# A change to a kernel

A Trainium2 kernel in raw Bass. Each change is traced through the code before it is run; then its result is given, and at the end why.

## The inputs

From the reference program:

~~~python
D_MODEL = 1024
BATCH = 1
SEQ = 256
DEPTH = 2
CTX_LEN = 256
GRID_W = 64
EPS = 1e-6
BR_WIDTH = D_MODEL // 2
N_BRANCH = 3
DA_SUB = 64
DA_VDIM = 2 * DA_SUB
DA_HEADS = BR_WIDTH // DA_VDIM
DA_QK = DA_HEADS * 2 * DA_SUB
BLOCK_Q = 128
ROPE_BASE = 10000.0
ROPE_NF = DA_SUB // 4
HY_WIDTH = BR_WIDTH
HY_SHORT = 3
HY_BANDS = 16
HY_EMB = 1 + 2 * HY_BANDS
HY_HIDDEN = 64
HY_TARGET = 1e-2
HY_FAST_DECAY = 0.3
HY_SLOW_DECAY = 1.5
HY_MIN_DECAY = math.log(HY_TARGET) / HY_SLOW_DECAY
HY_MAX_DECAY = math.log(HY_TARGET) / HY_FAST_DECAY
GM_WIDTH = BR_WIDTH
GM_GROUPS = 8
GM_CHUNK = 128
COL_K = 0
COL_V = COL_K + DA_QK
COL_Q = COL_V + BR_WIDTH
COL_GA = COL_Q + DA_QK
COL_HY = COL_GA + BR_WIDTH
COL_GB = COL_HY + 3 * HY_WIDTH
COL_GM = COL_GB + BR_WIDTH
COL_GC = COL_GM + 2 * GM_WIDTH
COL_MG = COL_GC + BR_WIDTH
COL_END = COL_MG + N_BRANCH * D_MODEL
DEPTH_2 = 1
HEAD_DIM = 64
ROPE_DIM = HEAD_DIM // 4
ROPE_THETA = 500000.0
NORM_EPS = 1e-6
ATTN_SCALE = HEAD_DIM ** -0.5
def setup_inputs(seed=0):
    out = dict(first_inputs(seed))
    for name, value in second_inputs(seed + 1).items():
        if name != "x":
            out[name + "_2"] = value
    return out
def setup_inputs(seed=0):
    import zlib
    import numpy as np
    out = dict(_drawn_inputs(seed))
    spreads = {}
    factors = {'ada_b': 2.77,
     'da_lambda': 6.628,
     'da_subln': 5.5,
     'hy_short_b': 3.892,
     'gm_ln_g': 8.0,
     'gm_ln_b': 8.0,
     'gm_bs': 3.044,
     'nsa_q_gain_2': 6.534,
     'nsa_kc_gain_2': 8.0,
     'nsa_ks_gain_2': 8.0,
     'nsa_kw_gain_2': 8.0,
     'nsa_pe_k_2': 8.0,
     'nsa_pe_v_2': 3.997,
     'moba_q_gain_2': 6.482,
     'moba_k_gain_2': 7.4,
     'g_ple_2': 3.849}
    for name, (base, spread) in spreads.items():
        noise = np.random.default_rng([zlib.crc32(name.encode()), seed]).standard_normal(out[name].shape)
        drawn = base * np.exp(spread * noise) if base else spread * noise
        out[name] = __import__('jax').numpy.asarray(drawn.astype(out[name].dtype))
    for name, factor in factors.items():
        out[name] = (out[name] * factor).astype(out[name].dtype)
    return out
~~~

## The kernel

This version passes the check below. Parts that the changes do not touch are left out, as marked.

~~~python
import math
from contextlib import ExitStack, contextmanager
import numpy as np
import concourse.bass as bass
from concourse import mybir
F32 = mybir.dt.float32
F32R = mybir.dt.float32r
I32 = mybir.dt.int32
ACT = mybir.ActivationFunctionType
ALU = mybir.AluOpType
AXX = mybir.AxisListType.X
P = 128
D = 1024
KT = D // P
TOK = 256
ALL = 2 * TOK
BR = 512
BT = BR // P
HEADS = 4
DEPTH = 2
# ... lines 21 to 26 left out
NCMP = 15
NEG = -1e30
TWO_PI = 2.0 * math.pi
# ... lines 30 to 32 left out
def pi_parts():
    parts, rest = [], TWO_PI
    for _ in range(3):
        scale = 2.0 ** (8 - math.ceil(math.log2(rest)))
        part = math.floor(rest * scale) / scale
# ... lines 38 to 40 left out
class Count:
    def __init__(self, sem):
        self.sem, self.off, self.sym = sem, 0, None
    def value(self, k=0):
        v = self.off + k
        return v if self.sym is None else self.sym + v
class Line:
    def __init__(self, eng, sem):
        self.eng, self.count = eng, Count(sem)
    def mark(self, ins):
        ins.then_inc(self.count.sem, 1)
        self.count.off += 1
        return (self.count, self.count.value())
    def wait(self, *marks):
        for m in marks:
            if m is not None:
                self.eng.wait_ge(m[0].sem, m[1])
    def last(self):
        return (self.count, self.count.value())
    def settle(self):
        self.eng.wait_ge(self.count.sem, self.count.value())
class Program:
    def __init__(self, nc, ctx, ins, out):
        self.nc, self.ctx, self.ins, self.out = nc, ctx, ins, out
        self.act = Line(nc.scalar, self.sem("act"))
        self.dve = Line(nc.vector, self.sem("dve"))
        self.pe = Line(nc.tensor, self.sem("pe"))
        self.hi = Count(self.sem("tile_hi"))
        self.lo = Count(self.sem("tile_lo"))
        self.used = Count(self.sem("tile_used"))
        self.free = Count(self.sem("bank_free"))
        self.arrived = [self.sem(f"tile_arrived{r}") for r in range(RAW)]
# ... lines 73 to 78 stand in the diff
        self.raw = sb("raw", [P, RAW, 1024])
        self.whi = sb("whi", [P, SPLIT, 1024], F32R)
        self.wlo = sb("wlo", [P, SPLIT, 1024], F32R)
        self.x = sb("x", [P, KT, ALL])
        self.hhi = sb("hhi", [P, KT, ALL], F32R)
        self.hlo = sb("hlo", [P, KT, ALL], F32R)
        at = nc.sbuf_base
        self.arena = sb("arena", [P, 24, ALL])
        self.arena_r = nc.alloc_sbuf_tensor_at("arena_r", [P, 24, ALL], F32R, offset=at)
# ... lines 88 to 94 stand in the diff
        return self.ctx.enter_context(self.nc.semaphore(name))
    def sb(self, name, shape, dt=F32):
        return self.ctx.enter_context(self.nc.sbuf_tensor(name, shape, dt))
    def load(self, name, dst=None, src=None, dt=F32, eng=None):
        src = self.ins[name] if src is None else src
        if dst is None:
            dst = self.sb(name + "_sb", list(src.shape), dt)[:]
        s = self.sem("in_" + name)
        (eng or self.nc.scalar).dma_start(dst, src).then_inc(s, 16)
        self.loads[name] = (dst, s)
        return dst
    def need(self, line, *names):
        for n in names:
            line.eng.wait_ge(self.loads[n][1], 16)
    @contextmanager
    def roll(self, n, **step):
        counts = {"act": self.act.count, "dve": self.dve.count, "pe": self.pe.count, "tile": self.used, "bank": self.free}
        start = {k: c.off for k, c in counts.items()}
        hi0, split0 = self.hi.off, self.split_at
        assert step["tile"] % SPLIT == 0 and step.get("bank", 0) % 4 == 0
        eng = (mybir.EngineType.PE, mybir.EngineType.Activation, mybir.EngineType.DVE)
        with self.nc.Fori(0, n, 1, engines=eng) as i:
            for k, c in counts.items():
                c.sym = i * step.get(k, 0) if step.get(k, 0) else None
            self.sym_tile = i * step["tile"]
            self.turns = n
            yield i
        for k, c in counts.items():
            assert c.off == start[k] + step.get(k, 0), (k, c.off - start[k], step.get(k, 0))
            c.off = start[k] + n * step.get(k, 0)
            c.sym = None
        self.split_at = split0 + n * step["tile"]
# ... lines 127 to 132 stand in the diff
            sp.dma_start(self.raw[:, r, :], w[r]).then_inc(self.arrived[r], 16)
# ... lines 134 to 141 left out
    def split(self):
# ... lines 143 to 149 left out
        if t >= SPLIT:
            act.wait_ge(self.used.sem, self.plus(t - SPLIT + 1))
        act.activation(self.whi[:, s, :], self.raw[:, r, :], ACT.Copy).then_inc(self.hi.sem, 1)
        dve.wait_ge(self.hi.sem, self.plus(t + 1))
        dve.tensor_tensor(self.wlo[:, s, :], self.raw[:, r, :], self.whi[:, s, :].bitcast(F32), ALU.subtract).then_inc(self.lo.sem, 1)
    def tile(self, products):
        self.split()
        t = self.used.off
        self.nc.tensor.wait_ge(self.lo.sem, self.plus(t + 1))
        s = t % SPLIT
        last = products(self.whi[:, s, :], self.wlo[:, s, :])
        last.then_inc(self.used.sem, 1)
        self.used.off += 1
        return (self.used, self.used.value())
    def bank(self):
        e = self.free.off
        if e >= 4:
            self.nc.tensor.wait_ge(self.free.sem, self.free.value(-3))
        return self.G[e % 4]
    def release(self, ins):
        ins.then_inc(self.free.sem, 1)
        self.free.off += 1
        return (self.free, self.free.value())
    def three(self, out, w_hi, w_lo, r_hi, r_lo, first, last):
        mm = self.nc.tensor.matmul
        mm(out, w_lo, r_hi, start=first, stop=False)
        mm(out, w_hi, r_lo, start=False, stop=False)
        return mm(out, w_hi, r_hi, start=False, stop=last)
    def feature_tile(self, n, rhs=None, col=0, nk=KT, bank=None):
        r_hi, r_lo = rhs or (self.hhi, self.hlo)
        def products(hi, lo):
            for k in range(nk):
                c = slice(col + k * P, col + (k + 1) * P)
# ... lines 183 to 202 stand in the diff
        self.dve.wait(a)
        return self.dve.mark(self.nc.vector.scalar_tensor_tensor(lo, src, scale, hi.bitcast(F32), ALU.mult, ALU.subtract))
    def rms(self, src, n, tiles, dst, waits):
        nc, bank = self.nc, self.M[0]
# ... lines 207 to 209 left out
        done = [None, None]
        for k in range(tiles):
            self.act.wait(done[k % 2])
# ... lines 213 to 216 left out
    def rsqrt(self, dst, src, mark, bias=None):
        p = dst.shape[0]
        self.act.wait(mark)
        a = self.act.mark(self.nc.scalar.activation(dst, src, ACT.Sqrt, bias=(self.eps if bias is None else bias)[0:p, :]))
        self.dve.wait(a)
        return self.dve.mark(self.nc.vector.reciprocal(dst, dst))
    def sine(self, dst, arg, tmp, mark, p, big=False, shift=0.0):
        v, dve = self.nc.vector, self.dve
        k = tmp
        parts = pi_parts()
# ... lines 227 to 242 left out
    def constants(self):
        nc, dve = self.nc, self.nc.vector
        self.mean_all = self.sb("mean_all", [P, P])[:]
        self.ident = self.loads["ident"][0]
        self.mean_128 = self.sb("mean_128", [P, P])[:]
        self.ones = self.sb("ones", [P, 1])[:]
        self.eps = self.sb("eps", [P, 1])[:]
        self.zero = self.sb("zero", [P, 1])[:]
        for ap, v in ((self.mean_all, 1.0 / D), (self.mean_128, 1.0 / P), (self.ones, 1.0), (self.eps, EPS), (self.zero, 0.0)):
            self.dve.mark(dve.memset(ap, v))
        self.const = self.dve.last()
        for line in (self.act, self.pe, self.dve):
            line.wait(self.const)
    def condition(self):
        nc = self.nc
        self.chi = self.sb("chi", [P, KT, 2], F32R)
        self.clo = self.sb("clo", [P, KT, 2], F32R)
        c = self.loads["cond"][0]
        th = self.sb("c_tanh", [P, KT, 2])[:]
        self.need(self.act, "cond")
        self.need(self.dve, "cond")
        a = self.act.mark(nc.scalar.activation(th, c, ACT.Tanh, scale=0.5))
        self.dve.wait(a)
# ... lines 266 to 286 stand in the diff
        def bc(name, n):
            return self.loads[name][0].unsqueeze(2).broadcast_to([P, n, 2])
        dve.mark(v.tensor_tensor(self.mod[:], self.mod[:], bc(f"ada_b{l}", 24), ALU.add))
# ... lines 290 to 293 left out
    def pre_norm(self, mod_mark, x_mark):
# ... lines 295 to 299 left out
        done = [None, None]
        for k in range(KT):
            t = self.tmp[:, 3 + k % 2, :]
            self.dve.wait(done[k % 2])
# ... lines 304 to 329 left out
    def rope(self, ap, n, cos, sin, perm, mark, bank, tmp):
        nc, v, dve = self.nc, self.nc.vector, self.dve
        self.pe.wait(mark)
        p = self.pe.mark(nc.tensor.matmul(bank[:, 0:n], perm, ap, start=True, stop=True))
        dve.wait(p)
        dve.mark(v.tensor_tensor(tmp[:, 0:n], bank[:, 0:n], sin, ALU.mult))
# ... lines 336 to 404 stand in the diff
        names = [f"hy_{n}{l}" for n in ("w1", "b1", "w2", "b2", "w3", "freq")]
        w3_at = self.y[0:64, 4:6, :].rearrange("p a n -> p (a n)")
        self.load(f"hy_w3{l}", w3_at, eng=nc.gpsimd)
        self.load(f"hy_decay{l}", self.y[:, 6:8, :], self.ins["hy_decay"], eng=nc.gpsimd)
        for line in (pe, dve):
# ... lines 410 to 417 left out
        for s, (w, b, kk) in enumerate(((w1, b1, 33), (w2, b2, 64))):
            pe.wait(m)
            p = pe.mark(nc.tensor.matmul(self.M[0][0:64, 0:TOK], w, src, start=True, stop=True))
# ... lines 421 to 426 stand in the diff
        for c, dst in ((0, f), (1, b)):
            for t in range(2):
# ... lines 429 to 434 stand in the diff
        act.wait(dve.last())
        pe.wait(dve.last())
# ... lines 437 to 442 stand in the diff
                p = nc.tensor.matmul(self.M[0][:, c:c + 1], sq[:, n, c * P:(c + 1) * P], self.ones, start=(n == 0), stop=(n == 3))
        p = pe.mark(p)
        m = self.rsqrt(self.hy_rs[:], self.M[0][:, 0:BT], p, self.zero)
# ... lines 446 to 452 stand in the diff
                for t in range(2):
                    p = nc.tensor.matmul(bank[:, :], dft[:, t, part * TOK + ft * P:part * TOK + (ft + 1) * P], src[:, t, :], start=(t == 0), stop=(t == 1))
                p = pe.mark(p)
                act.wait(p)
                act.mark(nc.scalar.activation(dst[:, ft, :], bank[:, :], ACT.Copy))
        return act.last(), dve.last()
# ... lines 459 to 465 stand in the diff
        self.need(pe, "idft", "ident")
        idft, dft = self.loads["idft"][0], self.loads["dft"][0]
# ... lines 468 to 475 stand in the diff
                for c in range(BT):
                    o = s * TOK + t * P
                    p = nc.tensor.transpose(b[:, c * P:(c + 1) * P], hy[:, 4 + c, o:o + P], self.ident)
# ... lines 479 to 487 stand in the diff
                re, im = self.M[2 * ft], self.M[2 * ft + 1]
                for part, b in ((0, re), (1, im)):
# ... lines 490 to 497 left out
                dve.mark(v.tensor_tensor(spec[:, 2 + ft, :], re[:, :], self.kim[:, ft, :], ALU.mult))
                dve.settle()
# ... lines 500 to 506 stand in the diff
                for k in range(4):
                    p = nc.tensor.matmul(b[:, 0:TOK], spec[:, k, c * P:(c + 1) * P], idft[:, k, :], start=(k == 0), stop=(k == 3))
# ... lines 509 to 512 left out
                dve.settle()
# ... lines 514 to 520 stand in the diff
        self.need(dve, f"ln_g{l}", f"ln_b{l}", f"gm_bs{l}")
# ... lines 522 to 528 stand in the diff
            dve.mark(v.bn_stats(st[:, 8:14], x))
            dve.settle()
            dve.mark(v.bn_aggr(st[:, 14:16], st[:, 8:14]))
            m = self.rsqrt(st[:, 16:17], st[:, 15:16], dve.last())
            dve.wait(m)
            dve.mark(v.tensor_scalar(x, x, st[:, 14:15], st[:, 16:17], ALU.subtract, ALU.mult))
            dve.settle()
            dve.mark(v.tensor_tensor(x, x, g, ALU.mult))
# ... lines 537 to 542 stand in the diff
        for t in range(ntt):
            for j in range(BT):
# ... lines 545 to 549 left out
                dve.wait(tm_read[j])
# ... lines 551 to 556 stand in the diff
        nc, v, dve, act = self.nc, self.nc.vector, self.dve, self.act
        dve.mark(v.memset(self.y[:, 0:KT, 0:n], 0.0))
        dve.settle()
        with self.roll(branches, tile=12, bank=8, act=8, dve=8) as i:
            rhs = gated(i)
            for pair in range(4):
                def terms(hi, lo):
                    for o in range(2):
                        nc.tensor.wait_ge(self.free.sem, self.free.value(o - 3))
# ... lines 566 to 571 left out
                for o in range(2):
# ... lines 573 to 576 left out
                    th = self.tmp[:, e % 2, 0:n]
                    act.eng.wait_ge(self.free.sem, self.free.value(-1))
                    a = act.mark(nc.scalar.activation(th, sel[:, 0:n], ACT.Tanh, scale=0.5))
                    dve.wait(a)
                    dve.mark(v.scalar_tensor_tensor(th, th, 1.0, self.G[e][:, 0:n], ALU.add, ALU.mult))
                    dve.settle()
# ... lines 583 to 588 stand in the diff
    n = TOK if last else ALL
    mod_mark = p.modulation(l)
# ... lines 591 to 687 stand in the diff
    return gated, n
def block1_out(p, n, m_mark, x_mark):
# ... lines 690 to 702 left out
    dve.wait(m, (p.free, p.free.value()))
# ... lines 704 to 712 left out
def second_norm(p, gain, x_mark):
# ... lines 714 to 719 left out
    done = [None, None]
    for k in range(KT):
        t = p.tmp[:, 3 + k % 2, 0:TOK]
        dve.wait(done[k % 2])
# ... lines 724 to 726 left out
def compress(p, z, which, X, xh, xl, hid):
# ... lines 728 to 741 left out
    banks = [p.M[1], p.M[2]]
    for g in range(4):
        def products(hi, lo):
            for q in range(4):
                jj = 4 * g + q
                for o in range(2):
                    c = slice(q * 256 + o * P, q * 256 + (o + 1) * P)
                    r = p.three(banks[o][:, 0:2 * NCMP], hi[:, c], lo[:, c], xh[:, jj, :], xl[:, jj, :], jj == 0, jj == 15)
            return r
# ... lines 751 to 753 left out
    th = p.tmp[:, 1, 0:4 * NCMP].rearrange("p (o n) -> p o n", o=2)
# ... lines 755 to 760 left out
def block2(p, x_mark):
    nc, v, dve, act, pe = p.nc, p.nc.vector, p.dve, p.act, p.pe
    pool = nc.gpsimd
    pool.wait_ge(x_mark[0].sem, x_mark[1])
# ... lines 765 to 771 left out
    dve.wait(x_mark)
    act.wait(x_mark)
    pe.wait(x_mark)
# ... lines 775 to 788 left out
    with p.roll(4, tile=4, bank=4) as i:
        for j in range(4):
            b = p.bank()
            u = p.tile(p.feature_tile(TOK, bank=b))
            act.wait(u)
# ... lines 794 to 811 stand in the diff
    hid = p.sb("cmp_hid", [P, 2, 2 * NCMP])[:]
    act.wait(z_mark)
# ... lines 814 to 842 left out
    tiles = [0, 1, 2, 3, 6, 7] + list(range(8, 16))
    pe.wait(act.last())
    done = [None, None]
    for n, zt in enumerate(tiles):
        act.wait(done[n % 2])
# ... lines 848 to 870 left out
    st = p.stat
    banks_read = None
    for i in range(2):
        nk = P * (i + 1)
        q_ = slice(i * P, (i + 1) * P)
        for j in range(4):
# ... lines 877 to 886 left out
            for ab in range(2):
                two, one = p.M[2 * ab], p.M[2 * ab + 1]
# ... lines 889 to 968 left out
    def ffn_pair(f):
# ... lines 970 to 974 left out
        act.eng.wait_ge(p.free.sem, p.free.value(-1))
        th = p.tmp[:, e % 2, 0:TOK]
# ... lines 977 to 986 left out
    with p.roll(5, tile=8, bank=4, act=8, dve=8) as i:
# ... lines 988 to 991 left out
    last = (p.free, p.free.value())
    pe.wait(last)
    out_banks = p.G + p.M
    def down(k, first, final):
        def products(hi, lo):
            for o in range(KT):
                c = slice(o * P, (o + 1) * P)
                m = p.three(out_banks[o][:, 0:TOK], hi[:, c], lo[:, c], ah[:, k, :], al[:, k, :], first, final)
            return m
# ... lines 1001 to 1003 left out
    with p.roll(4, tile=4) as i:
# ... lines 1005 to 1024 left out
    dve.wait((p.free, p.free.value()))
    outs = []
    for g in range(2):
        def products(hi, lo):
            for o in range(4):
                for k in range(2):
                    c = slice((o * 2 + k) * P, (o * 2 + k + 1) * P)
                    t = slice(k * TOK, (k + 1) * TOK)
                    m = p.three(p.M[o][:, 0:TOK], hi[:, c], lo[:, c], ph[:, t], pl[:, t], k == 0, k == 1)
            return m
# ... lines 1035 to 1043 left out
        nc.sync.wait_ge(outs[-1][0].sem, outs[-1][1])
# ... lines 1045 to 1051 left out
def program(nc, ins, out):
    with ExitStack() as ctx:
        p = Program(nc, ctx, ins, out)
        p.stored = p.sem("stored")
# ... lines 1056 to 1066 left out
        for line in (p.act, p.dve, p.pe):
            p.need(line, "x", "ctx")
# ... lines 1069 to 1074 stand in the diff
            m = p.merge(3, n, gated)
            x_mark = block1_out(p, n, m, x_mark)
            for line in (p.act, p.dve, p.pe):
                line.wait(x_mark)
        block2(p, x_mark)
        assert p.used.off == TILES, (p.used.off, TILES)
def _columns(w):
    k, n = w.shape
    return w.reshape(k // P, P, n // P, P).transpose(2, 1, 0, 3).reshape(n // P, P, k)
# ... lines 1084 to 1090 left out
def _layout(i):
    tiles = []
    def merged(ws, gates):
        for w, g in zip(ws, gates):
            b, s = _columns(w), _columns(g)
# ... lines 1096 to 1111 stand in the diff
    w = i["w_in_2"][0]
    order = [h for j in range(4) for h in (j, 4 + j)]
# ... lines 1114 to 1129 left out
    tiles.append(np.stack([g, u], axis=1).reshape(2 * FT, P, D))
# ... lines 1131 to 1202 left out
def kernel(**inputs):
# ... lines 1204 to 1207 left out
    ins = {n: nc.dram_tensor(f"in_{n}", x.shape, mybir.dt.from_np(x.dtype), kind="ExternalInput").ap() for n, x in arrays.items()}
# ... lines 1209 to 1213 left out
~~~

## The check

Each version is built for the chip and then run in the instruction-level simulator with its race detector on. The run must end, and the outputs must be finite and agree with the reference within bounds. A version can fail by a data race, a semaphore race, a deadlock, NaN or inf, wrong values, a read of memory that it has not written, or a refusal by the build. The simulator fills memory that was never written with NaN and refuses most reads of bytes that still belong to an earlier tile.

## Change 1, to the kernel above

~~~diff
--- before.py
+++ after.py
@@ -73,6 +73,7 @@
         self.split_at = 0
         self.sym_tile = None
         self.loads = {}
+        self.fillers = []
         self.G = [ctx.enter_context(nc.psum_tensor(f"gemm_bank{i}", [P, 512], F32)) for i in range(4)]
         self.M = [ctx.enter_context(nc.psum_tensor(f"misc_bank{i}", [P, 512], F32)) for i in range(4)]
         sb = self.sb
@@ -88,7 +89,7 @@
         self.y = sb("y", [P, 12, ALL])
         self.tmp = sb("tmp", [P, 5, ALL])
         self.kre, self.kim = self.y[:, 8:10, :], self.y[:, 10:12, :]
-        self.wt = self.arena[:, 12:14, :].rearrange("p a (b q) -> p (a b) q", q=TOK)
+        self.wt = self.y[:, 4:6, :].rearrange("p a (b q) -> p (a b) q", q=TOK)
         self.stat = sb("stat", [P, 40])
         self.hy_rs = sb("hy_rs", [P, BT])
     def sem(self, name):
@@ -127,6 +128,10 @@
         self.sym_tile = None
     def plus(self, v):
         return v if self.sym_tile is None else self.sym_tile + v
+    def fill(self, n=1):
+        while n and self.fillers:
+            self.fillers.pop(0)()
+            n -= 1
     def stream(self):
         sp, w, s_lo = self.nc.sync, self.ins["stream"], self.lo.sem
         for r in range(RAW):
@@ -183,20 +188,37 @@
                 m = self.three(bank[:, 0:n], hi[:, c], lo[:, c], r_hi[:, k, 0:n], r_lo[:, k, 0:n], k == 0, k == nk - 1)
             return m
         return products
-    def token_tiles(self, banks, ntt, width, first_k, last_k, k0):
-        def products(hi, lo):
-            for kk in range(2):
-                k = k0 + kk
-                for j in range(ntt):
-                    tk = slice(j * P, (j + 1) * P)
-                    c = slice(kk * 512, kk * 512 + width)
-                    m = self.three(banks[j][:, 0:width], self.hhi[:, k, tk], self.hlo[:, k, tk], hi[:, c], lo[:, c], k == 0, k == KT - 1)
-            return m
-        return products
-    def token_gemm(self, ntt, width=512):
-        for g in range(4):
-            u = self.tile(self.token_tiles(self.M, ntt, width, 0, 0, 2 * g))
-        return u
+    def token_gemm(self, ntt, evacuate, width=512):
+        banks = []
+        def one(g):
+            def run():
+                if g == 0:
+                    for j in range(ntt):
+                        self.nc.tensor.wait_ge(self.free.sem, self.free.value(j - 3))
+                        banks.append(self.G[(self.free.off + j) % 4])
+                def products(hi, lo):
+                    for kk in range(2):
+                        k = 2 * g + kk
+                        c = slice(kk * 512, kk * 512 + width)
+                        for j in range(ntt):
+                            tk = slice(j * P, (j + 1) * P)
+                            m = self.three(banks[j][:, 0:width], self.hhi[:, k, tk], self.hlo[:, k, tk], hi[:, c], lo[:, c], k == 0, k == KT - 1)
+                    return m
+                u = self.tile(products)
+                if g == 3:
+                    self.act.wait(u)
+                    for j in range(ntt):
+                        self.release(evacuate(j, banks[j]))
+            return run
+        return [one(g) for g in range(4)]
+    def feature_gemm(self, tiles, n, evacuate):
+        def one(j):
+            def run():
+                b = self.bank()
+                u = self.tile(self.feature_tile(n, bank=b))
+                self.release(evacuate(j, b, u))
+            return run
+        return [one(j) for j in range(tiles)]
     def halves(self, hi, lo, src, scale=1.0, waits=()):
         self.act.wait(*waits)
         a = self.act.mark(self.nc.scalar.activation(hi, src, ACT.Copy, scale=scale))
@@ -266,21 +288,44 @@
         d = self.dve.mark(nc.vector.scalar_tensor_tensor(th, th, 1.0, c, ALU.add, ALU.mult))
         self.dve.settle()
         self.cond_mark = self.halves(self.chi[:], self.clo[:], th, 0.5, (d,))
-        self.mod = self.sb("mod", [P, 24, 2])
+        self.mods = [self.sb(f"mod{l}", [P, 24, 2]) for l in range(DEPTH)]
         self.A = self.sb("modA", [P, KT, 2])
+    def modulation_gemm(self, l, rows):
+        nc, act, pe, dve = self.nc, self.act, self.pe, self.dve
+        banks = []
+        def one(c, k):
+            def run():
+                if k == 0:
+                    if c == 0:
+                        pe.wait(self.cond_mark)
+                    banks.clear()
+                    for j in range(2):
+                        if self.free.off + j >= 4:
+                            nc.tensor.wait_ge(self.free.sem, self.free.value(j - 3))
+                        banks.append(self.G[(self.free.off + j) % 4])
+                def products(hi, lo):
+                    for j in range(2):
+                        m = self.three(banks[j][0:2, :], self.chi[:, k, :], self.clo[:, k, :], hi[:, j * 512:(j + 1) * 512], lo[:, j * 512:(j + 1) * 512], k == 0, k == KT - 1)
+                    return m
+                u = self.tile(products)
+                if k == KT - 1:
+                    act.wait(u)
+                    if c:
+                        act.wait(self.turned)
+                    for j in range(2):
+                        done = self.release(nc.scalar.activation(rows[:, j, :], banks[j][0:2, :], ACT.Copy))
+                    b = self.bank()
+                    pe.wait(done)
+                    for m in range(8):
+                        t = nc.tensor.transpose(b[:, 2 * m:2 * m + 2], rows[:, m // 4, (m % 4) * P:(m % 4 + 1) * P], self.ident[0:2, 0:2])
+                    self.turned = pe.mark(t)
+                    dve.wait(self.turned)
+                    self.release(nc.vector.tensor_copy(self.mods[l][:, 8 * c:8 * c + 8, :], b[:, 0:16].rearrange("p (m s) -> p m s", s=2)))
+            return run
+        return [one(c, k) for c in range(3) for k in range(KT)]
     def modulation(self, l):
         nc = self.nc
-        self.pe.wait(self.cond_mark)
-        def one(m):
-            b = self.bank()
-            u = self.tile(self.feature_tile(2, (self.chi, self.clo), bank=b))
-            self.dve.wait(u)
-            self.release(nc.vector.tensor_copy(self.mod[:, m, :], b[:, 0:2]))
-        for m in range(8):
-            one(m)
-        with self.roll(4, tile=4, bank=4) as i:
-            for j in range(4):
-                one(i * 4 + (8 + j))
+        self.mod = self.mods[l]
         self.need(self.dve, f"ada_b{l}", f"norm_pre{l}", f"norm_post{l}")
         v, dve = nc.vector, self.dve
         self.dve.wait((self.free, self.free.value()))
@@ -336,69 +381,87 @@
         dve.mark(v.tensor_tensor(ap, ap, cos, ALU.mult))
         dve.settle()
         return dve.mark(v.tensor_tensor(ap, ap, tmp[:, 0:n], ALU.add))
-    def diff_attention(self, l, q_off, k_off, nkeys, Kt, Qt, V, neg_lam, marks):
+    def diff_attention(self, l, parts, Kt, Qt, V, neg_lam, marks):
         nc, v, dve, act, pe = self.nc, self.nc.vector, self.dve, self.act, self.pe
         st = self.stat
-        nkt = nkeys // P
-        j0 = k_off // P
+        S = (self.M[0], self.M[1])
+        units = [(part, h, i) for part in parts for h in range(HEADS) for i in range(2)]
         pe.wait(*marks)
         dve.wait(*marks)
-        pv_done = None
-        out_done = None
-        for h in range(HEADS):
-            wt_marks = []
-            for i in range(2):
-                S = [self.M[0], self.M[1]]
-                q = slice(q_off + i * P, q_off + (i + 1) * P)
-                for m in range(2):
-                    r = slice(m * 64, (m + 1) * 64)
-                    pe.mark(nc.tensor.matmul(S[m][:, 0:nkeys], Qt[r, h, q], Kt[r, h, k_off:k_off + nkeys], start=True, stop=True))
-                    dve.wait(pe.last())
-                    dve.mark(v.tensor_reduce(st[:, m:m + 1], S[m][:, 0:nkeys], AXX, ALU.max, negate=True))
-                dve.settle()
-                d = dve.mark(v.tensor_scalar(st[:, 2:4], st[:, 0:2], 0.125, None, ALU.mult))
-                act.wait(d)
-                for m in range(2):
-                    a = act.mark(nc.scalar.activation(self.tmp[:, m, 0:nkeys], S[m][:, 0:nkeys], ACT.Exp, bias=st[:, 2 + m:3 + m], scale=0.125, accum_out=st[:, 4 + m:5 + m]))
-                dve.wait(a)
-                dve.mark(v.reciprocal(st[:, 6:8], st[:, 4:6]))
-                dve.settle()
-                dve.mark(v.tensor_tensor(st[:, 7:8], st[:, 7:8], neg_lam, ALU.mult))
-                dve.mark(v.tensor_scalar(self.tmp[:, 0, 0:nkeys], self.tmp[:, 0, 0:nkeys], st[:, 6:7], None, ALU.mult))
-                dve.settle()
-                w = self.tmp[:, 2, 0:nkeys]
-                d = dve.mark(v.scalar_tensor_tensor(w, self.tmp[:, 1, 0:nkeys], st[:, 7:8], self.tmp[:, 0, 0:nkeys], ALU.mult, ALU.add))
-                pe.wait(d)
-                if wt_marks:
-                    pe.wait(wt_marks[-1])
-                for kt in range(nkt):
-                    p = nc.tensor.transpose(self.M[2][:, kt * P:(kt + 1) * P], w[:, kt * P:(kt + 1) * P], self.ident)
-                p = pe.mark(p)
-                act.wait(p)
-                if i == 0 and pv_done:
-                    act.wait(pv_done)
-                wt_marks.append(act.mark(nc.scalar.activation(
-                    self.wt[:, 0:nkt, i * P:(i + 1) * P], self.M[2][:, 0:nkeys].rearrange("p (k q) -> p k q", k=nkt), ACT.Copy)))
-            pe.wait(*wt_marks)
-            pe.wait(out_done)
+        w_read = [None, None]
+        wt_copied, pv_done, out_done, exp_done = [], [None], [None], [None]
+        def scores(u):
+            (q_off, k_off, nkeys), h, i = units[u]
+            q = slice(q_off + i * P, q_off + (i + 1) * P)
+            pe.wait(exp_done[0])
+            for m in range(2):
+                r = slice(m * 64, (m + 1) * 64)
+                p = pe.mark(nc.tensor.matmul(S[m][:, 0:nkeys], Qt[r, h, q], Kt[r, h, k_off:k_off + nkeys], start=True, stop=True))
+            return p
+        def softmax(u, s_mark):
+            nkeys = units[u][0][2]
+            c = 10 * (u % 2)
+            dve.wait(s_mark)
+            for m in range(2):
+                dve.mark(v.tensor_reduce(st[:, c + m:c + m + 1], S[m][:, 0:nkeys], AXX, ALU.max, negate=True))
+            dve.settle()
+            act.wait(dve.mark(v.tensor_scalar(st[:, c + 2:c + 4], st[:, c:c + 2], 0.125, None, ALU.mult)))
+            for m in range(2):
+                exp_done[0] = act.mark(nc.scalar.activation(self.tmp[:, m, 0:nkeys], S[m][:, 0:nkeys], ACT.Exp, bias=st[:, c + 2 + m:c + 3 + m], scale=0.125, accum_out=st[:, c + 4 + m:c + 5 + m]))
+        def weights(u):
+            nkeys = units[u][0][2]
+            c = 10 * (u % 2)
+            dve.wait(exp_done[0])
+            dve.mark(v.reciprocal(st[:, c + 6:c + 8], st[:, c + 4:c + 6]))
+            dve.settle()
+            dve.mark(v.tensor_tensor(st[:, c + 7:c + 8], st[:, c + 7:c + 8], neg_lam, ALU.mult))
+            dve.mark(v.tensor_scalar(self.tmp[:, 0, 0:nkeys], self.tmp[:, 0, 0:nkeys], st[:, c + 6:c + 7], None, ALU.mult))
+            dve.settle()
+            dve.wait(w_read[0])
+            return dve.mark(v.scalar_tensor_tensor(self.tmp[:, 2, 0:nkeys], self.tmp[:, 1, 0:nkeys], st[:, c + 7:c + 8], self.tmp[:, 0, 0:nkeys], ALU.mult, ALU.add))
+        def values(u, w_mark):
+            (q_off, k_off, nkeys), h, i = units[u]
+            nkt = nkeys // P
+            pe.wait(w_mark, *wt_copied[-1:])
             for kt in range(nkt):
-                p = nc.tensor.matmul(self.M[3][:, 0:TOK], V[:, j0 + kt, h * P:(h + 1) * P], self.wt[:, kt, :], start=(kt == 0), stop=(kt == nkt - 1))
-            pv_done = pe.mark(p)
-            dve.wait(pv_done)
-            out_done = dve.mark(v.tensor_copy(self.y[:, h, q_off:q_off + TOK], self.M[3][:, 0:TOK]))
+                p = nc.tensor.transpose(self.M[2][:, kt * P:(kt + 1) * P], self.tmp[:, 2, kt * P:(kt + 1) * P], self.ident)
+            w_read[0] = pe.mark(p)
+            act.wait(w_read[0], pv_done[0])
+            wt_copied.append(act.mark(nc.scalar.activation(
+                self.wt[:, 0:nkt, i * P:(i + 1) * P], self.M[2][:, 0:nkeys].rearrange("p (k q) -> p k q", k=nkt), ACT.Copy)))
+            if i == 0:
+                return
+            pe.wait(wt_copied[-1], out_done[0])
+            for kt in range(nkt):
+                p = nc.tensor.matmul(self.M[3][:, 0:TOK], V[:, k_off // P + kt, h * P:(h + 1) * P], self.wt[:, kt, :], start=(kt == 0), stop=(kt == nkt - 1))
+            pv_done[0] = pe.mark(p)
+            act.wait(pv_done[0])
+            out_done[0] = act.mark(nc.scalar.activation(self.y[:, h, q_off:q_off + TOK], self.M[3][:, 0:TOK], ACT.Copy))
+        softmax(0, scores(0))
+        for u in range(len(units)):
+            w = weights(u)
+            self.fill()
+            if u + 1 < len(units):
+                softmax(u + 1, scores(u + 1))
+            values(u, w)
+        self.fill(2)
         self.need(dve, f"subln{l}")
         init = 0.8 - 0.6 * math.exp(-0.3 * l)
+        n = len(parts) * TOK
+        scratch = [None, None]
+        act.settle()
+        act.wait(dve.last())
         for h in range(HEADS):
-            yh = self.y[:, h, q_off:q_off + TOK]
-            act.wait(out_done, dve.last())
-            a = act.mark(nc.scalar.activation(self.tmp[:, 0, 0:TOK], yh, ACT.Square))
+            yh, sq, r, b = self.y[:, h, 0:n], self.tmp[:, h % 2, 0:n], self.tmp[:, 2 + h % 2, 0:n], self.M[h % 2]
+            act.wait(scratch[h % 2])
+            a = act.mark(nc.scalar.activation(sq, yh, ACT.Square))
             pe.wait(a)
-            p = pe.mark(nc.tensor.matmul(self.M[0][:, 0:TOK], self.mean_128, self.tmp[:, 0, 0:TOK], start=True, stop=True))
-            m = self.rsqrt(self.tmp[:, 1, 0:TOK], self.M[0][:, 0:TOK], p)
-            dve.wait(m)
-            dve.mark(v.tensor_tensor(yh, yh, self.tmp[:, 1, 0:TOK], ALU.mult))
-            dve.settle()
-            dve.mark(v.tensor_scalar(yh, yh, self.loads[f"subln{l}"][0], 1.0 - init, ALU.mult, ALU.mult))
+            p = pe.mark(nc.tensor.matmul(b[:, 0:n], self.mean_128, sq, start=True, stop=True))
+            m = self.rsqrt(r, b[:, 0:n], p)
+            dve.settle()
+            dve.mark(v.scalar_tensor_tensor(yh, yh, self.loads[f"subln{l}"][0], r, ALU.mult, ALU.mult))
+            dve.settle()
+            scratch[h % 2] = dve.mark(v.tensor_scalar(yh, yh, 1.0 - init, None, ALU.mult))
         return dve.last()
     def hyena_filter(self, l):
         nc, v, dve, act, pe = self.nc, self.nc.vector, self.dve, self.act, self.pe
@@ -421,6 +484,7 @@
             dve.wait(p)
             dve.mark(v.tensor_scalar(arg, self.M[0][0:64, 0:TOK], b, fr[:, s:s + 1], ALU.add, ALU.mult))
             m = self.sine(hid, arg, k, dve.last(), 64)
+            self.fill(2)
             src = hid
         pe.wait(m)
         f, b = self.arena[:, 0:2, :], self.arena[:, 2:4, :]
@@ -429,6 +493,7 @@
                 p = pe.mark(nc.tensor.matmul(self.M[2 * c + t][:, :], hid[:, t * P:(t + 1) * P], w3[:, c * BR:(c + 1) * BR], start=True, stop=True))
                 dve.wait(p)
                 dve.mark(v.tensor_tensor(dst[:, t, :], self.M[2 * c + t][:, :], decay[:, t, :], ALU.mult))
+        self.fill(2)
         dve.settle()
         dve.mark(v.memset(b[0:1, 0, :], 0.0))
         dve.settle()
@@ -437,6 +502,7 @@
         sq = self.arena[:, 4:8, :]
         for n in range(4):
             a = act.mark(nc.scalar.activation(sq[:, n, :], self.arena[:, n, :], ACT.Square))
+        self.fill(2)
         pe.wait(a)
         for c in range(BT):
             for n in range(4):
@@ -446,7 +512,8 @@
         s, d = self.arena[:, 8:10, :], self.arena[:, 10:12, :]
         dve.mark(v.tensor_tensor(s, f, b, ALU.add))
         dve.mark(v.tensor_tensor(d, f, b, ALU.subtract))
-        pe.wait(dve.last())
+        self.fill(2)
+        pe.wait(dve.last(), m)
         for part, src, dst in ((0, s, self.kre), (1, d, self.kim)):
             for ft in range(2):
                 bank = self.M[(2 * part + ft) % 4]
@@ -459,7 +526,7 @@
     def hyena_conv(self, l, seqs, marks):
         nc, v, dve, act, pe = self.nc, self.nc.vector, self.dve, self.act, self.pe
         n = seqs * TOK
-        hy = self.arena[:, 12:24, :]
+        hy = self.arena[:, 0:12, :]
         for line in (dve, act, pe):
             line.wait(*marks)
         self.need(dve, f"hy_bias{l}")
@@ -468,8 +535,7 @@
         for c in range(BT):
             dve.mark(v.tensor_tensor(hy[:, 4 + c, 0:n], hy[:, 4 + c, 0:n], hy[:, 8 + c, 0:n], ALU.mult))
         pe.wait(dve.last())
-        ut = self.arena[:, 8:12, :]
-        prev = None
+        ut = self.arena[:, 12:16, :]
         for s in range(seqs):
             for t in range(2):
                 b = self.M[(2 * s + t) % 4]
@@ -479,9 +545,11 @@
                 p = pe.mark(p)
                 act.wait(p)
                 act.mark(nc.scalar.activation(ut[:, 2 * s + t, :], b[:, :], ACT.Copy))
-        pe.wait(act.last())
+        uts = act.last()
+        self.fill()
+        pe.wait(uts)
         for s in range(seqs):
-            spec = self.arena[:, 0:4, :]
+            spec = hy[:, 8:12, :]
             inv_done = None if s == 0 else pe.last()
             dve.wait(inv_done)
             for ft in range(2):
@@ -500,7 +568,9 @@
                 dve.mark(v.tensor_tensor(spec[:, ft, :], spec[:, ft, :], t0, ALU.subtract))
                 dve.mark(v.tensor_tensor(spec[:, 2 + ft, :], spec[:, 2 + ft, :], t1, ALU.add))
                 dve.settle()
-            pe.wait(dve.last())
+            specs = dve.last()
+            self.fill(1 if s == 0 and seqs > 1 else 2)
+            pe.wait(specs)
             o = slice(s * TOK, (s + 1) * TOK)
             for c in range(BT):
                 b = self.M[c]
@@ -514,7 +584,9 @@
                 dve.mark(v.scalar_tensor_tensor(yb, hy[:, 4 + c, o], self.loads[f"hy_bias{l}"][0][:, c:c + 1], yb, ALU.mult, ALU.add))
                 dve.settle()
                 dve.mark(v.tensor_tensor(yb, yb, hy[:, c, o], ALU.mult))
-            pe.wait(dve.last())
+            ybs = dve.last()
+            self.fill()
+            pe.wait(ybs)
         return dve.last()
     def gmlp(self, l, ntt, marks):
         nc, v, dve, act, pe = self.nc, self.nc.vector, self.dve, self.act, self.pe
@@ -522,7 +594,7 @@
         self.need(pe, f"gm_ws{l}")
         g, b_, ws, bs = (self.loads[f"{n}{l}"][0] for n in ("ln_g", "ln_b", "gm_ws", "gm_bs"))
         dve.wait(*marks)
-        u, vt = self.arena[:, 0:4, :], self.arena[:, 4:8, :]
+        u, vt = self.arena[:, 16:20, :], self.arena[:, 20:24, :]
         for t in range(ntt):
             x = vt[:, t, :]
             st = self.stat
@@ -537,6 +609,7 @@
             dve.settle()
             dve.mark(v.tensor_tensor(x, x, b_, ALU.add))
             dve.settle()
+            self.fill(2)
         pe.wait(dve.last())
         freed = [None] * 4
         tm_read = [None] * 4
@@ -551,6 +624,8 @@
                 dve.mark(v.tensor_tensor(tm[0:64, :], b[0:64, 0:P], bs[0:64, j, :], ALU.add))
                 freed[j] = dve.mark(v.tensor_tensor(tm[64:P, :], b[64:P, P:2 * P], bs[64:P, j, :], ALU.add))
                 dve.settle()
+                if j == 3:
+                    self.fill(2)
                 tm_read[j] = dve.mark(v.tensor_tensor(self.y[:, 8 + j, t * P:(t + 1) * P], tm, u[:, j, t * P:(t + 1) * P], ALU.mult))
         return dve.last()
     def merge(self, branches, n, gated):
@@ -583,6 +658,37 @@
                     acc = self.y[:, 2 * pair + o, 0:n]
                     self.release(v.tensor_tensor(acc, acc, th, ALU.add))
         return (self.free, self.free.value())
+def short_conv(p, l, n):
+    nc, v, dve, act = p.nc, p.nc.vector, p.dve, p.act
+    sw, seqs = p.loads[f"hy_sw{l}"][0], n // TOK
+    def evacuate(m, b, u):
+        act.wait(u)
+        o = p.arena[:, m, 0:n]
+        a = act.mark(nc.scalar.activation(o, b[:, 0:n], ACT.Identity, bias=sw[:, m, 3:4], scale=sw[:, m, 1:2]))
+        dve.wait(a)
+        o3 = o.rearrange("p (s t) -> p s t", s=seqs)
+        b3 = b[:, 0:n].rearrange("p (s t) -> p s t", s=seqs)
+        dve.mark(v.scalar_tensor_tensor(o3[:, :, 1:TOK], b3[:, :, 0:TOK - 1], sw[:, m, 0:1], o3[:, :, 1:TOK], ALU.mult, ALU.add))
+        dve.settle()
+        return v.scalar_tensor_tensor(o3[:, :, 0:TOK - 1], b3[:, :, 1:TOK], sw[:, m, 2:3], o3[:, :, 0:TOK - 1], ALU.mult, ALU.add)
+    return evacuate
+def gate_tile(p, n, slot, yt, j):
+    nc, v, dve, act = p.nc, p.nc.vector, p.dve, p.act
+    b = p.bank()
+    u = p.tile(p.feature_tile(n, bank=b))
+    act.wait(u)
+    th = p.tmp[:, 3 + j % 2, 0:n]
+    act.eng.wait_ge(p.free.sem, p.free.value(-1))
+    a = act.mark(nc.scalar.activation(th, b[:, 0:n], ACT.Tanh, scale=0.5))
+    dve.wait(a)
+    dve.mark(v.scalar_tensor_tensor(th, th, 1.0, b[:, 0:n], ALU.add, ALU.mult))
+    dve.settle()
+    d = dve.mark(v.tensor_tensor(th, th, yt, ALU.mult))
+    act.wait(d)
+    hi, lo = p.arena_r[:, slot, 0:n], p.arena_r[:, slot + 4, 0:n]
+    a = act.mark(nc.scalar.activation(hi, th, ACT.Copy, scale=0.5))
+    dve.wait(a)
+    p.release(v.scalar_tensor_tensor(lo, th, 0.5, hi.bitcast(F32), ALU.mult, ALU.subtract))
 def block1_layer(p, l, x_mark):
     nc, v, dve, act, pe = p.nc, p.nc.vector, p.dve, p.act, p.pe
     last = l == DEPTH - 1
@@ -591,97 +697,65 @@
     neg_lam = p.lam(l)
     h_mark = p.pre_norm(mod_mark, x_mark)
     pe.wait(h_mark)
-    K, Q, V = p.arena[:, 0:4, :], p.arena[:, 4:8, :], p.arena[:, 8:12, :]
-    for dst, width in ((K, ALL), (Q, n)):
-        for j in range(4):
-            b = p.bank()
-            u = p.tile(p.feature_tile(width, bank=b))
+    K, Q, V = p.arena[:, 12:16, :], p.arena[:, 16:20, :], p.arena[:, 20:24, :]
+    def copy_to(dst, width):
+        def evacuate(j, b, u):
             act.wait(u)
-            p.release(nc.scalar.activation(dst[:, j, 0:width], b[:, 0:width], ACT.Copy))
-    kq = (p.free, p.free.value())
-    u = p.token_gemm(4)
-    act.wait(u)
-    for j in range(4):
-        v_mark = act.mark(nc.scalar.activation(V[:, j, :], p.M[j][:, :], ACT.Copy))
+            return nc.scalar.activation(dst[:, j, 0:width], b[:, 0:width], ACT.Copy)
+        return evacuate
+    p.fillers += p.feature_gemm(4, ALL, copy_to(K, ALL)) + p.feature_gemm(4, n, copy_to(Q, n))
+    p.fillers += p.token_gemm(4, lambda j, b: nc.scalar.activation(V[:, j, :], b[:, :], ACT.Copy))
+    nc.gpsimd.wait_ge(x_mark[0].sem, x_mark[1])
+    p.fill()
+    filter_marks = p.hyena_filter(l)
+    p.fill(12)
+    kqv = (p.free, p.free.value())
     p.need(dve, "rope")
     p.need(pe, "rope", "perm1", "ident")
-    dve.wait(kq, v_mark)
-    pe.wait(v_mark)
+    dve.wait(kqv)
+    pe.wait(kqv, *filter_marks)
+    act.wait(*filter_marks)
+    p.need(act, f"hy_sw{l}")
+    p.need(dve, f"hy_sw{l}")
+    p.fillers += p.feature_gemm(12, n, short_conv(p, l, n))
     rope = p.loads["rope"][0]
     bank_read = [None] * 4
     for j in range(8):
         T = (K, Q)[j // 4]
         pe.wait(bank_read[j % 4])
-        m = bank_read[j % 4] = p.rope(T[:, j % 4, 0:TOK], TOK, rope[:, 0, :], rope[:, 1, :], p.loads["perm1"][0], kq if j < 4 else kq, p.M[j % 4], p.tmp[:, j % 2, :])
-    a = p.diff_attention(l, 0, 0, ALL, K, Q, V, neg_lam, (m,))
+        m = bank_read[j % 4] = p.rope(T[:, j % 4, 0:TOK], TOK, rope[:, 0, :], rope[:, 1, :], p.loads["perm1"][0], kqv, p.M[j % 4], p.tmp[:, j % 2, :])
+    parts = [(0, 0, ALL)] if last else [(0, 0, ALL), (TOK, TOK, TOK)]
+    a = p.diff_attention(l, parts, K, Q, V, neg_lam, (m,))
+    p.fill(12)
+    hy_mark = (p.free, p.free.value())
+    gu, vt = p.arena[:, 16:20, :], p.arena[:, 20:24, :]
+    ntt = n // P
+    def gelu_to(j, b, u):
+        act.wait(u)
+        return nc.scalar.activation(gu[:, j, 0:n], b[:, 0:n], ACT.Gelu)
+    p.fillers += p.feature_gemm(4, n, gelu_to)
+    p.fillers += p.token_gemm(ntt, lambda j, b: nc.scalar.activation(vt[:, j, :], b[:, :], ACT.Gelu))
+    b_mark = p.hyena_conv(l, seqs=n // TOK, marks=(a, hy_mark) + filter_marks)
+    nc.gpsimd.wait_ge(b_mark[0].sem, b_mark[1])
+    p.load(f"ln_g{l}", p.arena[:, 8, :], eng=nc.gpsimd)
+    p.load(f"ln_b{l}", p.arena[:, 9, :], eng=nc.gpsimd)
+    p.load(f"gm_ws{l}", p.arena[:, 10:12, :].rearrange("p a (g q) -> p (a g) q", q=P), eng=nc.gpsimd)
+    p.load(f"gm_bs{l}", p.arena[:, 12, :].rearrange("p (j q) -> p j q", q=P), eng=nc.gpsimd)
+    p.fill(8)
+    gm = (p.free, p.free.value())
+    act.wait(b_mark)
+    dve.wait(b_mark)
+    p.fillers += [(lambda j=j: gate_tile(p, n, j, p.y[:, j, 0:n], j)) for j in range(4)]
     if not last:
-        a = p.diff_attention(l, TOK, TOK, TOK, K, Q, V, neg_lam, (a, m))
-    pe.wait(a)
-    act.wait(a)
-    dve.wait(a)
-    nc.gpsimd.wait_ge(a[0].sem, a[1])
-    f_act, f_dve = p.hyena_filter(l)
-    p.need(act, f"hy_sw{l}")
-    p.need(dve, f"hy_sw{l}")
-    sw = p.loads[f"hy_sw{l}"][0]
-    hy = p.arena[:, 12:24, :]
-    seqs = n // TOK
-    dve_step = 2
-    with p.roll(3, tile=4, bank=4, act=4, dve=4) as i:
-        for j in range(4):
-            m = i * 4 + j
-            b = p.bank()
-            u = p.tile(p.feature_tile(n, bank=b))
-            act.wait(u)
-            o = hy[:, m, 0:n]
-            a = act.mark(nc.scalar.activation(o, b[:, 0:n], ACT.Identity, bias=sw[:, m, 3:4], scale=sw[:, m, 1:2]))
-            dve.wait(a)
-            o3 = o.rearrange("p (s t) -> p s t", s=seqs)
-            b3 = b[:, 0:n].rearrange("p (s t) -> p s t", s=seqs)
-            dve.mark(v.scalar_tensor_tensor(o3[:, :, 1:TOK], b3[:, :, 0:TOK - 1], sw[:, m, 0:1], o3[:, :, 1:TOK], ALU.mult, ALU.add))
-            dve.settle()
-            p.release(v.scalar_tensor_tensor(o3[:, :, 0:TOK - 1], b3[:, :, 1:TOK], sw[:, m, 2:3], o3[:, :, 0:TOK - 1], ALU.mult, ALU.add))
-    b_mark = p.hyena_conv(l, seqs, ((p.free, p.free.value()), f_act, f_dve))
-    for line in (pe, act, dve):
-        line.wait(b_mark)
-    nc.gpsimd.wait_ge(b_mark[0].sem, b_mark[1])
-    p.load(f"ln_g{l}", p.arena[:, 12, :], eng=nc.gpsimd)
-    p.load(f"ln_b{l}", p.arena[:, 13, :], eng=nc.gpsimd)
-    p.load(f"gm_ws{l}", p.arena[:, 14:16, :].rearrange("p a (g q) -> p (a g) q", q=P), eng=nc.gpsimd)
-    p.load(f"gm_bs{l}", p.arena[:, 16, :].rearrange("p (j q) -> p j q", q=P), eng=nc.gpsimd)
-    gu = p.arena[:, 0:4, :]
-    for j in range(4):
-        b = p.bank()
-        u = p.tile(p.feature_tile(n, bank=b))
-        act.wait(u)
-        p.release(nc.scalar.activation(gu[:, j, 0:n], b[:, 0:n], ACT.Gelu))
-    ntt = n // P
-    u = p.token_gemm(ntt)
-    act.wait(u)
-    for j in range(ntt):
-        act.mark(nc.scalar.activation(p.arena[:, 4 + j, :], p.M[j][:, :], ACT.Gelu))
-    c_mark = p.gmlp(l, ntt, (act.last(), (p.free, p.free.value())))
+        p.fillers += p.modulation_gemm(l + 1, p.arena[0:2, 13:15, :])
+    c_mark = p.gmlp(l, ntt, (gm, b_mark))
+    p.fill(4 + 24)
     for line in (pe, act, dve):
         line.wait(c_mark)
     arenaR = p.arena_r
-    with p.roll(3, tile=4, bank=4, act=8, dve=8) as i:
+    with p.roll(2, tile=4, bank=4, act=8, dve=8) as i:
         for j in range(4):
-            b = p.bank()
-            u = p.tile(p.feature_tile(n, bank=b))
-            act.wait(u)
-            th = p.tmp[:, 3 + j % 2, 0:n]
-            yt = p.y[:, i * 4 + j, 0:n]
-            act.eng.wait_ge(p.free.sem, p.free.value(-1))
-            a = act.mark(nc.scalar.activation(th, b[:, 0:n], ACT.Tanh, scale=0.5))
-            dve.wait(a)
-            dve.mark(v.scalar_tensor_tensor(th, th, 1.0, b[:, 0:n], ALU.add, ALU.mult))
-            dve.settle()
-            d = dve.mark(v.tensor_tensor(th, th, yt, ALU.mult))
-            act.wait(d)
-            hi, lo = arenaR[:, i * 8 + j, 0:n], arenaR[:, i * 8 + (4 + j), 0:n]
-            a = act.mark(nc.scalar.activation(hi, th, ACT.Copy, scale=0.5))
-            dve.wait(a)
-            p.release(v.scalar_tensor_tensor(lo, th, 0.5, hi.bitcast(F32), ALU.mult, ALU.subtract))
+            gate_tile(p, n, i * 8 + (8 + j), p.y[:, i * 4 + (4 + j), 0:n], j)
     pe.wait((p.free, p.free.value()))
     def gated(i):
         return (lambda k: arenaR[:, i * 8 + k, 0:n]), (lambda k: arenaR[:, i * 8 + (4 + k), 0:n])
@@ -794,18 +868,15 @@
             p.release(nc.scalar.activation(Z[:, i * 4 + j, :], b[:, 0:TOK], ACT.Copy))
     z_mark = (p.free, p.free.value())
     VM, VS = p.arena[:, 8:10, :], p.arena[:, 10:12, :]
-    u = p.token_gemm(2)
-    act.wait(u)
-    for j in range(2):
-        a = act.mark(nc.scalar.activation(VM[:, j, :], p.M[j][:, :], ACT.Copy))
-    pe.wait(a)
-    u = p.token_gemm(2, 280)
-    act.wait(u)
     gate = p.sb("gate2", [P, 2, 24])[:]
-    for j in range(2):
-        a = act.mark(nc.scalar.activation(VS[:, j, 0:256], p.M[j][:, 0:256], ACT.Copy))
-        a = act.mark(nc.scalar.activation(gate[:, j, :], p.M[j][:, 256:280], ACT.Tanh, scale=0.5))
-    dve.wait(a, z_mark)
+    def values_gates(j, b):
+        act.mark(nc.scalar.activation(VS[:, j, 0:256], b[:, 0:256], ACT.Copy))
+        return nc.scalar.activation(gate[:, j, :], b[:, 256:280], ACT.Tanh, scale=0.5)
+    p.fillers += p.token_gemm(2, lambda j, b: nc.scalar.activation(VM[:, j, :], b[:, :], ACT.Copy))
+    p.fillers += p.token_gemm(2, values_gates, 280)
+    p.fill(8)
+    a = (p.free, p.free.value())
+    dve.wait(a)
     dve.mark(v.tensor_scalar(gate, gate, 1.0, 0.5, ALU.add, ALU.mult))
     X = p.y[:, 10, 0:32 * NCMP].rearrange("p (a n) -> p a n", a=16)
     xh, xl = p.sb("cmp_xh", [P, 16, 2 * NCMP], F32R), p.sb("cmp_xl", [P, 16, 2 * NCMP], F32R)
@@ -1069,6 +1140,8 @@
         p.condition()
         for _ in range(AHEAD):
             p.split()
+        p.fillers += p.modulation_gemm(0, p.arena[0:2, 13:15, :])
+        p.fill(24)
         x_mark = p.const
         for l in range(DEPTH):
             gated, n = block1_layer(p, l, x_mark)
@@ -1096,16 +1169,22 @@
             for pair in range(4):
                 tiles.append(np.concatenate([b[2 * pair], b[2 * pair + 1]], axis=1)[None])
                 tiles.append(s[2 * pair:2 * pair + 2])
+    def ada(l):
+        tiles.append(i["ada_w"][l].reshape(KT, P, 3, 1024).transpose(2, 0, 1, 3).reshape(24, P, 1024))
     for l in range(DEPTH):
         w = i["w_in"][l]
-        tiles.append(_columns(i["ada_w"][l]))
+        if l == 0:
+            ada(0)
         tiles.append(_columns(w[:, 0:512]))
         tiles.append(_columns(w[:, 1024:1536]))
         tiles.append(_rows(w[:, 512:1024]))
         tiles.append(_columns(w[:, 2048:3584]))
         tiles.append(_columns(w[:, 4096:4608]))
         tiles.append(_rows(w[:, 4608:5120]))
-        for g in (1536, 3584, 5120):
+        tiles.append(_columns(w[:, 1536:2048]))
+        if l == 0:
+            ada(1)
+        for g in (3584, 5120):
             tiles.append(_columns(w[:, g:g + 512]))
         merged(list(i["w_branch"][l]), [w[:, 5632 + b * D:5632 + (b + 1) * D] for b in range(3)])
         tiles.append(_columns(i["w_out"][l]))
~~~

### Trace

1. Inventory.
- `fillers` and `fill(n)` are new: a list of closures that emit GEMM tiles between other work.
- `wt` moves from arena 12:14 to y 4:6.
- `token_gemm` and `feature_gemm` take G banks through `free`; `token_gemm` used M banks before.
- `modulation_gemm` writes [2,512] outputs, copies them to `rows` = arena[0:2,13:15], transposes with `ident[0:2,0:2]`, and copies to `mods[l]`.
- `diff_attention` is pipelined over units, with stat columns 0..7 and 10..17 in turn.
- The filter runs before attention. K, Q, V move to arena 12:24, `hy` to 0:12, `ut` to 12:16, `spec` to 8:12, `gu`/`vt` to 16:24, the gMLP parameters to 8:13.
- `gate_tile` serves four filler gates (slots 0..7) and a roll of 2 (slots 8..23).
- Block 2 uses the new `token_gemm`. The stream order changes.

2. Does the stream match the tile order? Layer 0 emits ada(0) 24, K 4, Q 4, V 4, hyena 12, GM 4, GM rows 4, gate A 4, ada(1) 24, gates B and C 8. The code queues 24, 4+4+4, 12, 4+4, 4, 24, then a roll of 2×4. Layer 1 drops both ada groups on both sides. Column starts 1536, 3584 and 5120 are GA, GB and GC. The ada reshape gives index c*8+k, the order of `[one(c, k) ...]`. The transposed column c*1024+m*128+p lands in `mods[:, 8c+m]`. They agree.

3. Banks. At start `free.off` is 0. For c=0 the row banks are G0 and G1; ACT releases both (free=2), the transpose takes G2, and DVE releases it (3). For c=1 the banks are G3 and G0; j=1 waits for `value(-2)`=1, which is G0's release. The transpose takes e=5, G1, waiting for 2, and `pe.wait(done)` asks for 5. Could ACT's later releases overtake a DVE release? Eight tiles separate them, and the later tiles' `lo` splits follow that release on DVE; the value of AHEAD is left out, but the split ring is at most 4 deep because `step["tile"] % SPLIT == 0` holds for a step of 4. For `token_gemm(4)`, j=3 waits for `value(0)`, all released. These counts hold.

4. Who writes what the transpose reads? `rows` is written by ACT, with `pe.wait(done)` in front. The other operand is `self.ident[0:2, 0:2]`. It comes from `self.ident = self.loads["ident"][0]`, a DMA whose completion is `in_ident`. `load` only issues it; `need` waits for its 16. In `modulation_gemm` the PE waits are `cond_mark`, `free`, `lo` and `done`; none is `in_ident`.

5. Does an earlier PE wait cover it? `constants` makes PE wait for `self.const`, a DVE count of memsets. `condition` has needs on `cond` for ACT and DVE only. The program's printed need is `p.need(line, "x", "ctx")`. The first printed PE wait on ident is `p.need(pe, "rope", "perm1", "ident")` in `block1_layer`, after `p.fill(24)` has emitted all 24 modulation closures. In the old code modulation used no transpose, so the first use of ident was in attention, behind that need. Lines 1056 to 1066 are left out and could hold another need; the printed ones do not.

6. Could the wait on x or ctx imply ident? The Trainium skill's DMA page says completion is not FIFO per issuing engine and that only the full semaphore count shows that a transfer's data has landed. So the DMA write of ident and the PE read of its first 2×2 corner are unordered. In time the DMA will probably land first, since eight weight tiles precede the read; a race detector looks at order, not luck.

7. Attention pipeline. Unit 0: scores, softmax. Trip u=0: weights on DVE, filler, scores(1) after `exp_done`, softmax(1), values(0). Does exp(1) overwrite tmp 0/1 while weights(0) reads them? ACT waits for DVE's scaled-maximum mark, issued after weights(0). M0/M1 reuse: the DVE reductions precede exp, and PE waits for exp. tmp 2 has `w_read`, M2 has `wt_copied[-1:]`, `wt` has `pv_done`, M3 has `out_done`. For the last unit no new scores are issued. The norm then waits through `act.settle()` and `act.wait(dve.last())`; tmp 2/3 are written by the Sqrt after a PE mark later than the transposes. Nothing open. Where `neg_lam` lives is left out.

8. Memory moves. Filter arena 0:12 against short_conv's output: `act.wait(*filter_marks)` precedes it. K over the old `rows`: the transposes complete before DVE reads `mods`, before `h_mark`, before the K matmuls. `wt` over hyena w3 and `yb` over `wt` are ordered by the filter marks and by `a`. `ut` and `gu` over K, Q, V follow `a`. `spec` over hy 8:12 follows the products that read those tiles. Gate slots 0..7 follow `b_mark`. The second `rows` follow ut's readers through the same mark. Where the filter's `hid` and `arg` lie is left out.

9. `gate_tile` inside gMLP: `if j == 3: self.fill(2)` sits between the writes of `tm` and its read. Could tmp 3 or 4 be clobbered? The first loop fills 2 per t. For ntt=4 that is 8, the four gates and four modulation closures; for ntt=2 it is exactly the four gates. So only modulation closures, which touch no tmp, reach that point.

10. Rolled gates: two ACT marks and two DVE marks per tile give 8 and 8 per trip, equal to `act=8, dve=8`. Slots reach 8+8+3+4=23, y reaches 11. Block 2's `VS` copy is marked, and the release after it on ACT covers it.

11. The new schedule mostly closes. The one unsupported access is the transposes' read of `ident` in the opening modulation, before any printed wait on `in_ident`. It does not depend on values and is met at the first row turn (c=0, k=7). Data from that DMA would most likely be there in time, so a reported data race is expected rather than bad numbers. The remaining doubt is a hidden need in the unprinted setup lines. Forecast: a data race on ident.

Verdict before the run: it fails with a data race (chance of passing: 36 in 100).

### Result

The version failed with a data race.

~~~text
RaceCondition: Single-core race (core 0)
READ(ident_sb) without proper synchronization with prior op WRITE(ident_sb) that updates in_ident to 16, but this READ only waited on in_ident >= 0. The prior op is SDMA packets on HWDGE queue of Activation (qActDynamicHW) engines 0,1,2,3,4,5,6,7,8,9,10,11,12,13,14,15 (#3 on engine 0).
Prior Instruction I-53 : ACT DMACopy out=[dt.float32@ident_sb_set:[[128, 128], [1, 128]]] in=[dt.float32@in_ident_set:[[128, 128], [1, 128]]] queue=qActDynamicHW mode=Copy oob_is_err=True cce_op=AluOpType.bypass single_packet=False ant_dge_precooked=True  update:S[in_ident]+=16
Current Instruction I-278 :  PE Matmult wait:S[bank_free]>=2 out=[dt.float32@gemm_bank2_set:[[512, 128], [1, 2]]] in=[dt.float32@ident_sb_set:[[128, 2], [1, 2]], dt.float32@arena_set+6656:[[12288, 2], [1, 128]]] start_tensor_calc=True stop_tensor_calc=True is_transpose=True tile_size=(32, 128) tile_position=(0, 0) 
~~~

## Trying a fix

Steps 4 to 6 found this: I-278, the first PE transpose, reads ident_sb with `in_ident` waited only to 0, while I-53 raises it to 16. A repair can give PE that wait before the transposes; beside `pe.wait(self.cond_mark)` it serves both `modulation_gemm` calls.

~~~diff
--- before.py
+++ after.py
@@ -299,4 +299,5 @@
                     if c == 0:
                         pe.wait(self.cond_mark)
+                        self.need(pe, "ident")
                     banks.clear()
                     for j in range(2):
~~~

PE meets the full count of 16 on `in_ident` before any transpose of either modulation, so the reported read is ordered. The load is issued earlier, as I-53, and waits on nothing that PE does later, so no deadlock is expected; no count changes. The run stopped at this race, so later moves of `wt`, the filter and the stat columns are untested. Their printed orders hold, but left-out lines leave some risk. Chance of passing: 77 in 100.

The patched version passed the check.

The pass confirms that the missing wait was the fault and that no second one lay behind it in the simulator; the patched version was not run on a chip. The patch cures the fault: PE waits for the load's full count. As the wait stands at c=0, k=0, PE's products on the first eight weight tiles, which do not read ident, now follow that load too; a wait just before the transposes at `k == KT - 1` would also do.

## Why change 1 failed

The message shows a wait for 0 where the load raises `in_ident` to 16. The rule is in the Trainium skill's DMA page: only the full count shows that a DMA's data has landed.

In the kernel before the change, modulation did no transpose, so the later `p.need(pe, "rope", "perm1", "ident")` came soon enough. On a chip no printed PE wait ahead of the read names that load either: if its data came late, `mods[0]` would be wrong. Eight weight tiles come first, so a stale read is possible rather than likely (not run).

The trace in hindsight. Steps 4 to 6 decided it, and step 11 adds the row turn at which it is met. The bank in the message, gemm_bank2 with `bank_free` >= 2, agrees with step 3's G2. Step 5 rested on left-out setup lines; the result settles that they hold no PE wait on ident that covers this read. The `neg_lam` and `hid`/`arg` places in steps 7 and 8, and AHEAD in step 3, were left open; the patched version's pass shows no fault there in the simulator.

To carry over. When a change moves or adds a read of a DMA-loaded constant to an earlier point in the program, look ahead of the new first read for a wait for that load's full count, on the reading engine's own queue or on another engine whose later mark the reading engine waits for.
